# Strassen operand sums built by accumulating DMAs as heads finish, with a rescheduled gate start, embedding prefetch and final normalisation

A Trainium2 kernel in Tile, reviewed for correctness before it was run.

## The reference

~~~python
import math
import jax, jax.numpy as jnp
from jax import lax
import numpy as np
D_MODEL = 2048
BATCH = 1
SEQ = 1024
DEPTH = 1
D_MIX = D_MODEL
SB_HEADS = 8
SB_HEAD_DIM = 128
SB_WIDTH = SB_HEADS * SB_HEAD_DIM
DF_HEADS = 8
DF_QK_DIM = 64
DF_V_DIM = 2 * DF_QK_DIM
DF_WIDTH = DF_HEADS * DF_V_DIM
ROPE_DIM = DF_QK_DIM // 4
ROPE_THETA = 500000.0
PLE_DIM = 256
Q_BLOCK = 128
NORM_EPS = 1e-6
SUBLN_EPS = 1e-5
LAMBDA_STD = 0.1
IN_SIZES = (SB_WIDTH, SB_WIDTH, SB_WIDTH, SB_WIDTH,
            DF_HEADS * 2 * DF_QK_DIM, DF_HEADS * 2 * DF_QK_DIM,
            DF_WIDTH, DF_WIDTH)
IN_COLS = sum(IN_SIZES)
kernel_name = "hybrid_stickbreak_diffattn_ple"
def rmsnorm(x, g, eps=NORM_EPS):
    xf = x.astype(jnp.float32)
    y = xf * lax.rsqrt(jnp.mean(xf * xf, axis=-1, keepdims=True) + eps)
    return (y * g.astype(jnp.float32)).astype(x.dtype)
def partial_rope(x, pos):
    half = ROPE_DIM // 2
    inv_freq = ROPE_THETA ** (-jnp.arange(0, ROPE_DIM, 2, dtype=jnp.float32) / ROPE_DIM)
    ang = pos.astype(jnp.float32)[:, None] * inv_freq[None, :]
    cos = jnp.cos(ang)[:, None, None, :].astype(x.dtype)
    sin = jnp.sin(ang)[:, None, None, :].astype(x.dtype)
    x1 = x[..., :half]
    x2 = x[..., half:ROPE_DIM]
    rot = jnp.concatenate([x1 * cos - x2 * sin, x2 * cos + x1 * sin], axis=-1)
    return jnp.concatenate([rot, x[..., ROPE_DIM:]], axis=-1)
def stick_breaking_attention(q, k, v):
    B, S, H, Dh = q.shape
    nb = S // Q_BLOCK
    scale = Dh ** -0.5
    kpos = jnp.arange(S)
    qb = q.reshape(B, nb, Q_BLOCK, H, Dh).transpose(1, 0, 2, 3, 4)
    def block(args):
        qi, bi = args
        z = jnp.einsum('bqhd,bkhd->bhqk', qi, k).astype(jnp.float32) * scale
        qpos = bi * Q_BLOCK + jnp.arange(Q_BLOCK)
        mask = kpos[None, :] < qpos[:, None]
        log_not_beta = jnp.where(mask, -jax.nn.softplus(z), 0.0)
        later = lax.cumsum(log_not_beta, axis=3, reverse=True) - log_not_beta
        w = jnp.where(mask, jnp.exp(jax.nn.log_sigmoid(z) + later), 0.0)
        return jnp.einsum('bhqk,bkhd->bqhd', w.astype(v.dtype), v)
    out = lax.map(block, (qb, jnp.arange(nb)))
    return out.transpose(1, 0, 2, 3, 4).reshape(B, S, H, Dh)
def differential_attention(q, k, v, lam):
    B, S, H, _, dq = q.shape
    nb = S // Q_BLOCK
    scale = dq ** -0.5
    kpos = jnp.arange(S)
    qb = q.reshape(B, nb, Q_BLOCK, H, 2, dq).transpose(1, 0, 2, 3, 4, 5)
    def block(args):
        qi, bi = args
        s = jnp.einsum('bqhcd,bkhcd->bhcqk', qi, k).astype(jnp.float32) * scale
        qpos = bi * Q_BLOCK + jnp.arange(Q_BLOCK)
        mask = kpos[None, :] <= qpos[:, None]
        pr = jax.nn.softmax(jnp.where(mask, s, -jnp.inf), axis=-1)
        a = pr[:, :, 0] - lam * pr[:, :, 1]
        return jnp.einsum('bhqk,bkhd->bqhd', a.astype(v.dtype), v)
    out = lax.map(block, (qb, jnp.arange(nb)))
    return out.transpose(1, 0, 2, 3, 4).reshape(B, S, H, v.shape[-1])
def setup_inputs(seed: int = 0) -> dict:
    key = jax.random.key(seed)
    ks = jax.random.split(key, 16)
    f32 = jnp.float32
    nrm = lambda k, shape, scale: jax.random.normal(k, shape, f32) * scale
    return {
        "x": nrm(ks[0], (BATCH, SEQ, D_MODEL), 1.0),
        "p": nrm(ks[1], (DEPTH, BATCH, SEQ, PLE_DIM), 1.0),
        "norm_mix_g": 1.0 + nrm(ks[2], (DEPTH, D_MODEL), 0.02),
        "w_in": nrm(ks[3], (DEPTH, D_MODEL, IN_COLS), D_MODEL ** -0.5),
        "lambda_q1": nrm(ks[4], (DEPTH, DF_QK_DIM), LAMBDA_STD),
        "lambda_k1": nrm(ks[5], (DEPTH, DF_QK_DIM), LAMBDA_STD),
        "lambda_q2": nrm(ks[6], (DEPTH, DF_QK_DIM), LAMBDA_STD),
        "lambda_k2": nrm(ks[7], (DEPTH, DF_QK_DIM), LAMBDA_STD),
        "subln_g": 1.0 + nrm(ks[8], (DEPTH, DF_V_DIM), 0.02),
        "w_out": nrm(ks[9], (DEPTH, D_MIX, D_MODEL), D_MIX ** -0.5),
        "norm_ple_g": 1.0 + nrm(ks[10], (DEPTH, D_MODEL), 0.02),
        "w_ple_gate": nrm(ks[11], (DEPTH, D_MODEL, D_MODEL), D_MODEL ** -0.5),
        "w_ple_proj": nrm(ks[12], (DEPTH, PLE_DIM, D_MODEL), PLE_DIM ** -0.5),
        "norm_final_g": 1.0 + nrm(ks[13], (D_MODEL,), 0.02),
    }
def reference(x, p, norm_mix_g, w_in, lambda_q1, lambda_k1, lambda_q2, lambda_k2, subln_g,
              w_out, norm_ple_g, w_ple_gate, w_ple_proj, norm_final_g):
    B, S, _ = x.shape
    pos = jnp.arange(S)
    split_at = [int(v) for v in np.cumsum(IN_SIZES)[:-1]]
    h = x
    for i in range(DEPTH):
        lambda_init = 0.8 - 0.6 * math.exp(-0.3 * i)
        hn = rmsnorm(h, norm_mix_g[i])
        proj = hn @ w_in[i]
        sb_q, sb_k, sb_v, sb_g, df_q, df_k, df_v, df_g = jnp.split(proj, split_at, axis=-1)
        sb_shape = (B, S, SB_HEADS, SB_HEAD_DIM)
        sb_out = stick_breaking_attention(sb_q.reshape(sb_shape), sb_k.reshape(sb_shape),
                                          sb_v.reshape(sb_shape)).reshape(B, S, SB_WIDTH)
        qk_shape = (B, S, DF_HEADS, 2, DF_QK_DIM)
        dq = partial_rope(df_q.reshape(qk_shape), pos)
        dk = partial_rope(df_k.reshape(qk_shape), pos)
        lam = (jnp.exp(jnp.sum(lambda_q1[i] * lambda_k1[i]).astype(jnp.float32))
               - jnp.exp(jnp.sum(lambda_q2[i] * lambda_k2[i]).astype(jnp.float32))
               + lambda_init)
        df_out = differential_attention(dq, dk, df_v.reshape(B, S, DF_HEADS, DF_V_DIM), lam)
        df_out = rmsnorm(df_out, subln_g[i], SUBLN_EPS) * (1.0 - lambda_init)
        df_out = df_out.reshape(B, S, DF_WIDTH)
        mixed = jnp.concatenate([sb_out * jax.nn.silu(sb_g), df_out * jax.nn.silu(df_g)], axis=-1)
        h = h + mixed @ w_out[i]
        gate = jax.nn.sigmoid(rmsnorm(h, norm_ple_g[i]) @ w_ple_gate[i])
        h = h + gate * (p[i] @ w_ple_proj[i])
    return rmsnorm(h, norm_final_g)
_drawn_inputs = setup_inputs
def setup_inputs(seed=0):
    import zlib
    import numpy as np
    out = dict(_drawn_inputs(seed))
    spreads = {}
    factors = {'norm_mix_g': 3.93,
     'lambda_k1': 6.312,
     'lambda_q2': 6.707,
     'subln_g': 69.371,
     'norm_ple_g': 200.0,
     'norm_final_g': 21.283,
     'p': 3.172,
     'w_ple_gate': 4.517,
     'w_ple_proj': 3.175}
    for name, (base, spread) in spreads.items():
        noise = np.random.default_rng([zlib.crc32(name.encode()), seed]).standard_normal(out[name].shape)
        drawn = base * np.exp(spread * noise) if base else spread * noise
        out[name] = __import__('jax').numpy.asarray(drawn.astype(out[name].dtype))
    for name, factor in factors.items():
        out[name] = (out[name] * factor).astype(out[name].dtype)
    return out
~~~

## The kernel before

This version passed the check below.

Parts that the change does not touch are left out, as marked.

~~~python
import math
from collections import deque
from contextlib import ExitStack
from functools import partial
import numpy as np
import concourse.bass as bass
import concourse.tile as tile
from concourse import mybir
from concourse import bacc as _bacc
from concourse.bass_utils import run_bass_kernel_spmd
F32 = mybir.dt.float32
F32R = mybir.dt.float32r
BF16 = mybir.dt.bfloat16
AF = mybir.ActivationFunctionType
ALU = mybir.AluOpType
AX = mybir.AxisListType
P = 128
D = 2048
S = 1024
HALF = 512
NK = D // P
H = 8
SB_SCALE = 128.0 ** -0.5
DF_SCALE = 64.0 ** -0.5
ORDER1 = [*range(16)]
ORDER0 = [*range(8, 16), 0, 4, 1, 5, 2, 6, 3, 7]
EPS = 1e-6
SUB_EPS = 1e-5
GAPS, GAPD = 5, 6
LATS = 12, 14
LATD = 11, 20
NORM_LAT = 11
LAM0 = 0.8 - 0.6 * math.exp(0.0)
NEG = -1.0e30
def build(nc, tc, ap):
    with ExitStack() as ctx:
        _body(ctx, nc, tc, ap)
def _body(ctx, nc, tc, ap):
    PSUM = bass.MemoryType.PSUM
    const = ctx.enter_context(tc.tile_pool(name="const", bufs=1))
    xp = ctx.enter_context(tc.tile_pool(name="xp", bufs=1))
    wp = ctx.enter_context(tc.tile_pool(name="wp", bufs=2))
    ev = ctx.enter_context(tc.tile_pool(name="ev", bufs=1))
    pp = ctx.enter_context(tc.tile_pool(name="pp", bufs=2, space=PSUM))
    dram = ctx.enter_context(tc.tile_pool(name="dram", bufs=1, space=bass.MemoryType.DRAM))
    V, G, A, T = nc.vector, nc.gpsimd, nc.scalar, nc.tensor
    gvec = const.tile([P, 3, NK], F32, name="gvec", tag="gvec")
    nc.sync.dma_start(gvec, ap["gvec"])
    ident = const.tile([P, P], F32, name="ident", tag="ident")
    masks = const.tile([P, 2, P], BF16, name="masks", tag="masks")
    subg = const.tile([P, 1], F32, name="subg", tag="subg")
    lamv = ev.tile([P, 4, 64], F32, name="lamv", tag="sm", bufs=5)
    onesr = const.tile([P, P], F32R, name="onesr", tag="onesr")
    ones = onesr.bitcast(F32)
    G.memset(ones, 1.0 / P)
    eps6 = const.tile([P, 1], F32, name="eps6", tag="eps6")
    G.memset(eps6, EPS)
    eps5 = const.tile([P, 1], F32, name="eps5", tag="eps5")
    G.memset(eps5, SUB_EPS)
    lsum = const.tile([P, 2], F32, name="lsum", tag="lsum")
    lam = const.tile([P, 1], F32, name="lam", tag="lam")
    qzs = [const.tile([P, 2, HALF], F32R, name=f"qz{i}", tag=f"qz{i}") for i in range(2)]
# ... lines 63 to 70 left out
    lastadd, lastx, lastw, lastsig = [None], [None], [None], [None]
    def rstd_from(ms, scale, eps_t, eps, out, t):
        A.activation(out, ms, AF.Ln, bias=eps_t[:, 0:1], scale=scale)
        A.activation(out, out, AF.Exp, scale=-0.5)
# ... lines 75 to 77 left out
    class SumSq:
        def __init__(self, pool, tag, bufs=1, sq=("sq", 2)):
            self.sq = sq
            self.acc = pool.tile([P, HALF], F32, name="ssq", tag=tag, bufs=bufs)
            self.first = True
            self.tail = []
        def add(self, t, eng=G):
# ... lines 85 to 87 left out
            else:
                s = ev.tile([P, HALF], F32, name="sq", tag=self.sq[0], bufs=self.sq[1])
                A.activation(s, t, AF.Square)
                lastadd[0] = eng.tensor_tensor(self.acc, self.acc, s, op=ALU.add)
        def add_last(self, ts):
            for t in ts:
                s = ev.tile([P, HALF], F32, name="sq", tag="sq", bufs=2)
                A.activation(s, t, AF.Square)
                self.tail.append(s)
        def rstd(self, pool, tag):
            ps = pp.tile([P, HALF], F32, name="ssps", tag="t")
# ... lines 99 to 102 left out
            out = pool.tile([P, HALF], F32, name="rstd", tag=tag, bufs=1)
            rstd_from(ps, 1.0 / NK, eps6, EPS, out, self.acc)
            return out
    def split_scaled(kt, src, gcol, place=None):
        place = kt if place is None else place
        h = xp.tile([P, HALF], F32R, name=f"xh{kt}", tag=f"xh{place}")
        l = xp.tile([P, HALF], F32R, name=f"xl{kt}", tag=f"xl{place}")
        if gcol is None:
            lastx[0] = A.copy(h, src)
            V.tensor_tensor(l, src, h.bitcast(F32), op=ALU.subtract)
        else:
            lastx[0] = A.activation(h, src, AF.Copy, scale=gcol)
            V.scalar_tensor_tensor(l, src, gcol, h.bitcast(F32), op0=ALU.mult, op1=ALU.subtract)
        return h, l
    KT = [2 * pc + k2 + 8 * kh for pc in range(4) for k2 in range(2) for kh in range(2)]
    def wprep(wsrc, pc, by_halves=False):
        raw = wp.tile([P, 2, 2, 2, P], F32, name="wraw", tag="wraw", bufs=2)
        hi = wp.tile([P, 2, 2, 2, P], F32R, name="whi", tag="whi")
        lo = wp.tile([P, 2, 2, 2, P], F32R, name="wlo", tag="wlo")
        def part(o):
            lastw[0] = nc.sync.dma_start(raw[:, o], wsrc[pc][:, o])
            A.copy(hi[:, o], raw[:, o])
            V.tensor_tensor(lo[:, o], raw[:, o], hi[:, o].bitcast(F32), op=ALU.subtract)
        part(slice(0, 1 if by_halves else 2))
        return hi, lo, partial(part, slice(1, 2))
    class Stream:
        def __init__(self):
            units = [ap["w_in"][hd][i] for order in (ORDER1, ORDER0) for hd in order for i in range(2)]
            self.todo = deque((w, pc) for w in units for pc in range(4))
            self.ready = deque()
        def gates(self):
            units = [ap["w_gate"][u] for _ in range(2) for u in range(8)]
            self.todo = deque((w, pc) for w in units[:-1] for pc in range(4))
            self.prep()
        def prep(self, by_halves=False):
            hi, lo, second = wprep(*self.todo.popleft(), by_halves=by_halves)
            self.ready.append((hi, lo))
            return second
        def take(self):
            if not self.ready:
                self.prep()
            r = self.ready.popleft()
            if self.todo and len(self.ready) < 1:
                self.prep()
            return r
    class Side:
        def __init__(self):
            self.q = []
            self.now = 0
        def add(self, steps):
            self.q = sorted(self.q + [(self.now + t, fn) for t, fn in steps], key=lambda e: e[0])
        def tick(self):
# ... lines 155 to 159 left out
    def unit(X, acc=None, mid=None):
        if acc is None:
            acc = [pp.tile([P, HALF], F32, name=f"acc{c}", tag="acc", bufs=2) for c in range(2)]
        for pc in range(4):
# ... lines 164 to 166 left out
            for c in range(2):
                for j in range(4):
# ... lines 169 to 172 left out
                    T.matmul(acc[c], hi[:, k2, kh, c, :], xh, start=first, stop=False)
                    T.matmul(acc[c], hi[:, k2, kh, c, :], xl, start=False, stop=False)
                    T.matmul(acc[c], lo[:, k2, kh, c, :], xh, start=False, stop=last)
                    side.tick()
        return acc
    mixed_d = dram.tile([2, NK, P, HALF], F32, name="mixed_d", tag="mixed_d")
    comb_d = dram.tile([2, 4, 4, P, HALF], F32, name="comb_d", tag="comb_d")
    h_d = dram.tile([2, NK, P, HALF], F32, name="h_d", tag="h_d")
    part_d = dram.tile([8, P, HALF], F32, name="part_d", tag="part_d")
    half_d = dram.tile([2, NK, P, HALF], F32, name="half_d", tag="half_d")
    k_d = dram.tile([2 * H, P, 2 * HALF], F32R, name="k_d", tag="k_d")
    kl_d = dram.tile([H, P, HALF], F32R, name="kl_d", tag="kl_d")
    v_d = dram.tile([2 * H, P, 2 * HALF], F32R, name="v_d", tag="v_d")
    KA = [[(8 + i, 12 + i) for i in range(4)], [(i, 4 + i) for i in range(4)]]
    def combine(ph, i):
        a, b = KA[ph][i]
        if lastput[0] is not None:
            with tc.issue_after(lastput[0].ins):
                return combine_(ph, i, a, b)
        return combine_(ph, i, a, b)
    lastput = [None]
    def combine_(ph, i, a, b):
        t = []
        for src in (mixed_d[0, a], mixed_d[0, b], mixed_d[1, a], mixed_d[1, b]):
            x = ev.tile([P, HALF], F32, name="cmb", tag="xt", bufs=4)
            nc.sync.dma_start(x, src)
            t.append(x)
        a21, a22, a11, a12 = t
        G.tensor_tensor(a22, a21, a22, op=ALU.add)
        G.tensor_tensor(a21, a21, a11, op=ALU.subtract)
        G.tensor_tensor(a11, a22, a11, op=ALU.subtract)
        G.tensor_tensor(a12, a12, a11, op=ALU.subtract)
        for j, x in enumerate((a22, a11, a21, a12)):
            nc.sync.dma_start(comb_d[ph, j, i], x)
    def attention(at, pz, half, hd, q, qz, K, KL, VV, sg, vf):
        sb = hd < H
        nkey = HALF * len(K)
        nb = nkey // P
        ws = {}
# ... lines 212 to 215 left out
        def scores(c, rb):
            z = pz.tile([P, S], F32, name="z", tag="z")
            rs = slice(rb * P, rb * P + P)
            for ki, k in enumerate(K):
                c0 = min(rb * P, HALF - 256) if ki == 0 else 0
# ... lines 221 to 235 left out
            if rb == 3:
                zm = ev.tile([P, P], F32, name="zm", tag="zm", bufs=1)
# ... lines 238 to 241 left out
        def weights(rb, c):
# ... lines 243 to 245 left out
            if sb:
                pt = at.tile([P, S], F32, name="pt", tag="pt")
                bt = at.tile([P, S], F32, name="bt", tag="bt", bufs=3)
                st = at.tile([P, S], F32, name="st", tag="st")
# ... lines 250 to 255 left out
            mx = at.tile([P, 1], F32, name="mx", tag="mx", bufs=8)
            V.reduce_max(mx, z[:, vw], axis=AX.X, negate=True)
            et = at.tile([P, S], F32, name="et", tag="pt" if c else "bt", bufs=2 if c else 3)
            l = at.tile([P, 1], F32, name="l", tag="l", bufs=8)
# ... lines 260 to 269 left out
        def values():
            vps = pp.tile([P, 4, P], F32, name="vps", tag="t")
            for j in range(4):
                T.transpose(vps[:, j, :], vf[:, j * P:(j + 1) * P], ident)
            v = at.tile([P, 2, 4, P], F32R, name="v", tag="v")
# ... lines 275 to 279 left out
        def turn(pr, g):
            g0 = 2 * (pr + g)
            tp = pp.tile([P, 2, 2 * P], F32, name="tp", tag="t")
# ... lines 283 to 287 left out
            wh = at.tile([P, 2, 2 * P], F32R, name="awh", tag="awh")
            wl = at.tile([P, 2, 2 * P], F32R, name="awl", tag="awl")
            if g == 0:
                lead = at.tile([P, 2, P], F32R, name="lead", tag="lead")
# ... lines 292 to 300 left out
        def mix(pr, g):
            if g == 0:
                avs[pr] = pp.tile([P, 4, P], F32, name="av", tag="t")
            av4 = avs[pr]
            av = av4[:, 2:4, :].rearrange("p a b -> p (a b)")
            for j in range(2):
# ... lines 307 to 315 left out
                T.matmul(av, vv[:, 1, blk % 4, :], wh, start=False, stop=False)
                T.matmul(av, vv[:, 0, blk % 4, :], wl, start=False, stop=last)
            if not last:
                return
            ms_ = slice(pr * 2 * P, (pr + 1) * 2 * P)
            sm = ev.tile([P, 2, P], F32, name="sm", tag="sm", bufs=5)
            A.copy(sm[:, 1, :], av4[:, 3, :])
            V.reduce_sum(sm[:, 0, :], av4[:, 0:3, :].rearrange("p a b -> p b a"), axis=AX.X)
            av = sm.rearrange("p a b -> p (a b)")
            if sb:
                V.tensor_tensor(sg[:, ms_], av, sg[:, ms_], op=ALU.mult)
                if pr == 1:
                    nc.sync.dma_start(mixed_d[half, hd], sg)
                return
            sq = ev.tile([P, 2 * P], F32, name="sqv", tag="sm", bufs=5)
            A.activation(sq, av, AF.Square)
            V.scalar_tensor_tensor(sg[:, ms_], av, subg[:, 0:1], sg[:, ms_], op0=ALU.mult, op1=ALU.mult)
            sqh = ev.tile([P, 2 * P], F32R, name="sqh", tag="sm", bufs=5)
            sql = ev.tile([P, 2 * P], F32R, name="sql", tag="sm", bufs=5)
            A.copy(sqh, sq)
            V.tensor_tensor(sql, sq, sqh.bitcast(F32), op=ALU.subtract)
            sqs[pr] = sq, sqh, sql
        def norm(pr):
            ms_ = slice(pr * 2 * P, (pr + 1) * 2 * P)
            sq, sqh, sql = sqs[pr]
            msq = pp.tile([P, 2 * P], F32, name="msq", tag="t")
            T.matmul(msq, onesr, sqh, start=True, stop=False)
            T.matmul(msq, onesr, sql, start=False, stop=True)
            rs_ = ev.tile([P, 2 * P], F32, name="rsub", tag="sm", bufs=5)
            rstd_from(msq, 1.0, eps5, SUB_EPS, rs_, sq)
            V.tensor_tensor(sg[:, ms_], sg[:, ms_], rs_, op=ALU.mult)
            if pr == 1:
                nc.sync.dma_start(mixed_d[half, hd], sg)
        n0 = nb // 2
        n1 = n0 - 1
        if sb:
# ... lines 352 to 354 left out
        gap = GAPS if sb else GAPD
        last = t0 + gap * (n0 - 1)
        s3 = [last + 1 + 4 * c for c in range(len(s0))]
        t1 = s3[-1] + (LATS[half] if sb else LATD[half])
        steps = [(t, partial(weights, rb, c)) for rb, ts in enumerate((s0, s1, s2, s3)) for c, t in enumerate(ts)]
        steps.append((s1[-1] + 2, values))
        for pr, t, n in ((0, t0, n0), (1, t1, n1)):
            for g in range(n):
# ... lines 363 to 369 left out
    with tc.tile_pool(name="at", bufs=2) as at, tc.tile_pool(name="pz", bufs=2, space=PSUM) as pz:
        SWAP = [i + 8 if i < 8 else i - 8 if i < 16 else i for i in range(32)]
# ... lines 372 to 374 left out
        for half in (1, 0):
            tsl = slice(half * HALF, half * HALF + HALF)
            X = {}
            if half == 1:
# ... lines 379 to 381 left out
                for i in range(8):
# ... lines 383 to 385 left out
                    x2 = at.tile([P, 2, HALF], F32, name="x2", tag=("bt", "pt", "k2", "v2")[i % 4], bufs=(3, 2, 2, 2)[i % 4])
# ... lines 387 to 400 left out
            else:
                for kt in KT:
                    xt = ev.tile([P, HALF], F32, name="xt", tag="xt", bufs=4)
                    nc.sync.dma_start(xt, ap["xT"][kt * P:(kt + 1) * P, tsl])
                    X[kt] = split_scaled(kt, xt, gvec[:, 0, kt:kt + 1])
            cs = at.tile([P, 2, HALF], F32, name="cs", tag="cs", bufs=1)
            if half == 0:
                G.dma_start(cs, ap["rope"][:, :, tsl])
            for hd in (ORDER0, ORDER1)[half]:
                sb = hd < H
                def f32t(nm):
                    return ev.tile([P, HALF], F32, name=nm, tag="f", bufs=4)
# ... lines 413 to 416 left out
                if half == 1 and hd == 0:
# ... lines 418 to 436 left out
                    za = pz.tile([P, 2, HALF], F32, name="za", tag="z")
                    acc2 = unit(X, acc=[za[:, 0, :], za[:, 1, :]])
                rstd = rstds[half]
                q = at.tile([P, 2, HALF], F32R, name="q", tag="q")
                k = at.tile([P, 2, HALF + P], F32R, name="k", tag="k")
# ... lines 442 to 447 left out
                KL = None if sb else at.tile([P, 2, HALF], F32R, name="kl", tag="st")
# ... lines 449 to 483 left out
                sg = at.tile([P, HALF], F32, name="sg", tag="sg", bufs=3)
# ... lines 485 to 491 left out
                K = [k]
                VV = []
                if half == 1:
                    G.dma_start(k_d[hd].rearrange("p (a b) -> p a b", a=2), k[:, :, 0:HALF])
                    if not sb:
                        G.dma_start(kl_d[hd - H], KL[:, 0, :])
                else:
                    k2 = at.tile([P, 2, HALF], F32R, name="k2", tag="k2")
                    G.dma_start(k2.rearrange("p a b -> p (a b)"), k_d[hd])
                    if not sb:
                        G.dma_start(KL[:, 1, :], kl_d[hd - H])
                    v2 = at.tile([P, 2, 4, P], F32R, name="v2", tag="v2")
                    G.dma_start(v2.rearrange("p a b c -> p (a b c)"), v_d[hd])
                    K.append(k2)
                    VV.append(v2)
                side.add(attention(at, pz, half, hd, q, qz, K, KL, VV, sg, vf))
                if half == 1 and hd == H:
                    pin = lastw[0].ins
                    ss0 = SumSq(ev, "ssq")
                    for kt in range(NK):
                        xt = ev.tile([P, HALF], F32, name="xs", tag="xt", bufs=4)
                        with tc.issue_after(pin):
                            nc.sync.dma_start(xt, ap["xT"][kt * P:(kt + 1) * P, 0:HALF])
                        ss0.add(xt)
                if half == 1 and hd == H + 2:
                    rstds[0] = ss0.rstd(ev, "rstd0")
                if half == 0 and hd >= H:
                    for kt in (2 * (hd - H), 2 * (hd - H) + 1):
                        for hf in range(2):
                            with tc.issue_after(lastw[0].ins):
                                nc.sync.dma_start(h_d[hf, kt], ap["xT"][kt * P:(kt + 1) * P, hf * HALF:hf * HALF + HALF])
                if half == 0 and hd < H and hd:
                    n = ORDER0.index(hd) - H
                    combine(*((0, n - 1) if n < 5 else (1, n - 5)))
        h = {}
        hpair = {}
        rst = {}
        H1 = (None, None, "k2", "v2", "q", "k", "v", "cs")
        H0 = ("k2", "v2", "q", "bt", "bt", "bt", "pt", "pt")
        BUFS = {"cs": 1, "bt": 3}
        def pair(nm, tag, dt=F32, shape=(P, 2, HALF)):
            return at.tile(list(shape), dt, name=nm, tag=tag, bufs=BUFS.get(tag, 2))
        def rows2(nm, u):
            return ap[nm].rearrange("(a k p) t -> k p a t", a=2, p=P)[u]
        def gained(half, ch):
            A.activation(h[half, ch], h[half, ch], AF.Copy, scale=gvec[:, 2, ch:ch + 1])
        def final(half, ts, r, us, eng=V):
            o = slice(half * HALF + ts.start, half * HALF + ts.stop)
            for u in us:
# ... lines 541 to 555 left out
        def load_h(half, u):
            tag = (H0, H1)[half][u]
            with tc.issue_after(lastw[0].ins):
                if tag:
                    hp = pair(f"h{half}_{u}", tag)
                    nc.sync.dma_start(hp, h_d[half].rearrange("(a k) p t -> k p a t", a=2)[u])
                    hpair[half, u] = hp
                    hc = [hp[:, c, :] for c in range(2)]
                else:
                    hc = []
                    for c in range(2):
                        t = ev.tile([P, HALF], F32, name=f"h1_{u}_{c}", tag="f", bufs=4)
                        nc.sync.dma_start(t, h_d[half, u + 8 * c])
                        hc.append(t)
            for c in range(2):
                h[half, u + 8 * c] = hc[c]
        def embedding(half):
            for k in range(2):
                praw = ev.tile([P, HALF], F32, name="praw", tag="xt", bufs=4)
                nc.sync.dma_start(praw, ap["pT"][k * P:(k + 1) * P, half * HALF:half * HALF + HALF])
                A.copy(ph[:, k, :], praw)
                V.tensor_tensor(pl[:, k, :], praw, ph[:, k, :].bitcast(F32), op=ALU.subtract)
        plss = {}
        plws = {}
        def plew(half, u):
            wr = ev.tile([P, 2, 2, P], F32, name="pw", tag="xt", bufs=4)
            nc.sync.dma_start(wr, ap["w_pp"][u])
            wh = at.tile([P, 2, 2, P], F32R, name="pwh", tag="awh")
            wl = at.tile([P, 2, 2, P], F32R, name="pwl", tag="awl")
            A.copy(wh, wr)
            V.tensor_tensor(wl, wr, wh.bitcast(F32), op=ALU.subtract)
            plws[half, u] = wh, wl
        def ple(half, u):
            wh, wl = plws.pop((half, u))
            z = pz.tile([P, 2, HALF], F32, name="ple", tag="z")
            for c in range(2):
                for k in range(2):
                    T.matmul(z[:, c, :], wh[:, k, c, :], ph[:, k, :], start=k == 0, stop=False)
                    T.matmul(z[:, c, :], wh[:, k, c, :], pl[:, k, :], start=False, stop=False)
                    T.matmul(z[:, c, :], wl[:, k, c, :], ph[:, k, :], start=False, stop=k == 1)
            pls = pair("pls", "st")
            A.copy(pls, z)
            plss[half, u] = pls
        def gated(half, u, acc, rstd):
            pls = plss.pop((half, u))
            for c in range(2):
                ch = u + 8 * c
                gt = at.tile([P, HALF], F32, name="gt", tag="sg", bufs=3)
                V.tensor_tensor(gt, acc[c], rstd, op=ALU.mult)
                last_[0] = A.activation(gt, gt, AF.Sigmoid)
                V.tensor_tensor(gt, gt, pls[:, c, :], op=ALU.mult)
                last_[1] = V.tensor_tensor(h[half, ch], h[half, ch], gt, op=ALU.add)
                if u < 7:
                    s2.add(h[half, ch])
                    gained(half, ch)
        PLACE = {
# ... lines 612 to 619 left out
        XC = {}
        def load_operand(ph, nm, i):
# ... lines 622 to 626 left out
            if where == "x":
                hi = xp.tile([P, HALF], F32R, name=f"c{nm}h", tag=f"xh{t}")
                lo = xp.tile([P, HALF], F32R, name=f"c{nm}l", tag=f"xl{t}")
            else:
                hl = at.tile([P, 2, HALF], F32R, name=f"c{nm}", tag=t, bufs=2)
                hi, lo = hl[:, 0, :], hl[:, 1, :]
            raw = lo.bitcast(F32)
            nc.sync.dma_start(raw, src)
            def split():
                A.copy(hi, raw)
                V.tensor_tensor(lo, raw, hi.bitcast(F32), op=ALU.subtract)
                XC[nm, i] = hi, lo
            return split
        def operand(ph, nm, i):
            load_operand(ph, nm, i)()
        WRING = [("wp", "whi"), ("at", "bt"), ("wp", "wlo"), ("at", "bt"), ("wp", "whi"), ("at", "bt"), ("wp", "wlo"),
                 ("at", "st"), ("at", "cs"), ("at", "st")]
        wq = {}
        def put(o, ph, hf, ch):
            if ph:
                lastput[0] = G.dma_start(h_d[hf, ch], o, accum_op=ALU.add)
            else:
                lastput[0] = G.dma_start(half_d[hf, ch], o)
        def ftile():
            return ev.tile([P, HALF], F32, name="hc", tag="f", bufs=4)
        def product(u, ph, nm, o, start, tick=False):
            wh, wl = wq.pop((u, ph, nm))
            for k in range(4):
                xh, xl = XC[nm, k]
                w = slice(k * P, k * P + P)
                T.matmul(o, wh[:, w], xh, start=start and k == 0, stop=False, skip_group_check=True)
                T.matmul(o, wh[:, w], xl, start=False, stop=False, skip_group_check=True)
                T.matmul(o, wl[:, w], xh, start=False, stop=k == 3, skip_group_check=True)
                if tick:
                    side.tick()
        def wfirst(u):
            raw = wp.tile([P, 2, 4 * P], F32, name="wraw", tag="wraw", bufs=2)
            nc.sync.dma_start(raw, ap["w_out"][u, 0].rearrange("k p c f -> p k c f")[:, :, 0, :])
            hi = wp.tile([P, 2, 4 * P], F32R, name="wfh", tag="whi")
            lo = wp.tile([P, 2, 4 * P], F32R, name="wfl", tag="wlo")
# ... lines 667 to 675 left out
        for u in range(0, 8, 2):
            aa = [pp.tile([P, HALF], F32, name="pa", tag="acc", bufs=2) for _ in range(2)]
            for i in range(2):
                product(u + i, 0, "A11", aa[i], True, tick=True)
                s1 = ev.tile([P, HALF], F32, name="s1", tag="sq", bufs=2)
# ... lines 681 to 699 left out
        rawt = [wp.tile([P, 2, 4 * P], F32, name="wraw", tag="wraw", bufs=2) for _ in range(2)]
        B = {11: rawt[0][:, 0], 12: rawt[0][:, 1], 21: rawt[1][:, 0], 22: rawt[1][:, 1]}
        b22 = ev.tile([P, 4 * P], F32, name="b22", tag="ssq")
        UNITS = [(ph, u) for ph in range(2) for u in range(8)]
# ... lines 704 to 711 left out
        T_ = {}
        def diff(nm, tag, a, b):
            t = at.tile([P, 4 * P], F32, name=nm, tag=tag)
# ... lines 715 to 738 left out
        def whigh():
            i = len(wmade)
            if i == len(wtodo):
                return
            n, nm, fn = wtodo[i]
            src = fn()
            pool, tag = WRING[i % len(WRING)]
            if pool == "wp":
                t = wp.tile([P, 2, 4 * P], F32R, name="wpr", tag=tag)
            else:
                t = at.tile([P, 2, 4 * P], F32R, name="wpr", tag=tag, bufs=BUFS.get(tag, 2))
            A.copy(t[:, 0], src)
            wmade.append((src, t))
        def wlow():
            i = wlate[0]
            if i == len(wtodo):
                return
            wlate[0] += 1
            n, nm, _ = wtodo[i]
            src, t = wmade[i]
            wmade[i] = None
            V.tensor_tensor(t[:, 1], src, t[:, 0].bitcast(F32), op=ALU.subtract)
            ph, u = UNITS[n]
            wq[u, ph, nm] = t[:, 0], t[:, 1]
            if nm == "S4":
                wload(n + 2, 22)
        xq = deque()
        slot = [0]
        def prod(u, ph, nm, o, start):
# ... lines 768 to 770 left out
            wlow()
            if ph == 0 and u == 7:
                xq.extend((slot[0] + 2, load_operand(1, nm, i)) for i in range(4))
            if ph == 1 and u == 7 and nm != "S4":
# ... lines 775 to 778 left out
        GX = {}
        GP = {"A11": 0, "S2": 4, "A12": 8, "S4": 12}
        def gate_loads(nm):
# ... lines 782 to 784 left out
            for i, kt in enumerate(KT[GP[nm]:GP[nm] + 4]):
                place = PLACE[nm][i][1]
                hi = xp.tile([P, HALF], F32R, name=f"xh{kt}", tag=f"xh{place}")
                lo = xp.tile([P, HALF], F32R, name=f"xl{kt}", tag=f"xl{place}")
                raw = lo.bitcast(F32)
                nc.sync.dma_start(raw, h_d[1, kt])
                def split(kt=kt, hi=hi, lo=lo, raw=raw):
                    A.activation(hi, raw, AF.Copy, scale=gvec[:, 1, kt:kt + 1])
                    V.scalar_tensor_tensor(lo, raw, gvec[:, 1, kt:kt + 1], hi.bitcast(F32), op0=ALU.mult, op1=ALU.subtract)
# ... lines 794 to 802 left out
        for _ in range(4):
            whigh()
            if len(wmade) > 1:
                wlow()
        prev = None
        def rest_of(st_, first):
            u, ph, b, c, s1, u2 = st_
            nm, o_, t, hf, ch = ("A22", b, s1, 0, u) if first else ("S4", c, u2, 1, u + 8)
            prod(u, ph, nm, o_, False)
            o = ftile()
            V.tensor_tensor(o, o_, t, op=ALU.add)
            put(o, ph, hf, ch)
        for ph in range(2):
            for u in range(8):
                last = ph == 1 and u == 7
                r = {}
                for e in ((1, u), (1, u + 8), (0, u), (0, u + 8)) if ph else ():
                    r[e] = ev.tile([P, HALF], F32, name="hr", tag="xt", bufs=4)
                    nc.sync.dma_start(r[e], half_d[e])
                s1 = ev.tile([P, HALF], F32, name="s1", tag="sq", bufs=2)
                if ph:
                    a = pp.tile([P, HALF], F32, name="pa", tag="acc", bufs=2)
                    prod(u, ph, "A11", a, True)
                    A.copy(s1, a)
                    if prev:
                        rest_of(prev, True)
                else:
                    nc.sync.dma_start(s1, part_d[u])
                if ph == 0 and u % 3 == 2:
                    b, c = [pp.tile([P, HALF], F32, name="pb", tag="acc", bufs=2) for _ in range(2)]
                else:
                    bc = pz.tile([P, 2, HALF], F32, name="pbc", tag="z")
                    b, c = bc[:, 0, :], bc[:, 1, :]
                prod(u, ph, "S2", b, True)
                u2 = at.tile([P, HALF], F32, name="u2", tag="sg", bufs=3)
                V.tensor_tensor(u2, b, s1, op=ALU.add)
                if ph:
                    V.tensor_tensor(u2, u2, r[1, u + 8], op=ALU.add)
                def p2():
                    prod(u, ph, "A12", a, False)
                    o = ftile()
                    V.tensor_tensor(o, a, r[1, u], op=ALU.add)
                    put(o, ph, 1, u)
                if ph:
                    if prev:
                        rest_of(prev, False)
                    if not last:
                        p2()
                    prod(u, ph, "S1", c, True)
                else:
                    if prev:
                        rest_of(prev, True)
                    prod(u, ph, "S1", c, True)
                    if prev:
                        rest_of(prev, False)
                prod(u, ph, "S3", b, False)
                u3 = at.tile([P, HALF], F32, name="u3", tag="sg", bufs=3)
                V.tensor_tensor(u3, b, s1, op=ALU.add)
                if ph:
                    V.tensor_tensor(u3, u3, r[0, u + 8], op=ALU.add)
                o = ftile()
                V.tensor_tensor(o, c, u3, op=ALU.add)
                put(o, ph, 0, u + 8)
                if ph:
                    V.tensor_tensor(s1, s1, r[0, u], op=ALU.add)
                if last:
                    p2()
                prev = u, ph, b, c, s1, u2
                if ph == 0 and u == 1:
                    combine(1, 3)
                if ph == 0 and 1 <= u < 5:
                    for nm, i in (("A11", u - 1), ("A12", u - 1)):
                        xq.append((slot[0] + 3, load_operand(1, nm, i)))
        ph = pair("ph", "k", F32R)
        pl = pair("pl", "v", F32R)
        embedding(1)
        plew(1, 0)
        stream.gates()
        rest_of(prev, True)
        plew(1, 1)
        rest_of(prev, False)
        xq.extend((slot[0], fn) for fn in gate_loads("S4"))
        while xq and len(xq) > 8:
            xq.popleft()[1]()
        last_ = [None, None]
        X = GX
        ple(1, 0)
        ple(1, 1)
        for _ in range(len(xq) - 4):
            xq.popleft()[1]()
        plew(1, 2)
        s2 = SumSq(ev, "ssq")
        def xrest():
            while xq:
                xq.popleft()[1]()
        acc0 = unit(X, mid={2: xrest})
        man2.__exit__(None, None, None)
        ss1 = SumSq(ev, "rstd1")
        for u in range(8):
            load_h(1, u)
            for c in range(2):
                ss1.add(h[1, u + 8 * c])
        za = pz.tile([P, 2, HALF], F32, name="za", tag="z")
        rs = []
        acc1 = unit(X, acc=[za[:, 0, :], za[:, 1, :]], mid={3: lambda: rs.append(ss1.rstd(ev, "rstd0"))})
        rstd = rs[0]
        ss0 = SumSq(ev, "rstd1")
        gated(1, 0, acc0, rstd)
        gated(1, 1, acc1, rstd)
        for u in range(2, 8):
            ple(1, u)
            if u < 7:
                plew(1, u + 1)
            else:
                embedding(0)
                plew(0, 0)
            acc = unit(X)
            for v in ((0, 1), (2, 3), (4,), (5,), (6,), (7,))[u - 2]:
                load_h(0, v)
                for c in range(2):
                    ss0.add(h[0, v + 8 * c])
            gated(1, u, acc, rstd)
        X = {}
        for kt in KT:
            X[kt] = split_scaled(kt, h[0, kt], gvec[:, 1, kt:kt + 1])
        s2.add_last([h[1, 7], h[1, 15]])
        for u in range(8):
            ple(0, u)
            if u < 7:
                plew(0, u + 1)
            if u == 7:
                pls = plss[0, 7]
# ... lines 935 to 951 left out
        for pc in range(4):
            raw = wp.tile([P, 2, 2, 2, P], F32, name="wraw", tag="wraw", bufs=2)
            nc.sync.dma_start(raw, ap["w_gate"][7][pc])
            for k2 in range(2):
                kk = 2 * pc + k2
                if kk < 2:
                    hl = [ev.tile([P, 2, 2, P], F32R, name=f"wz{kk}_{i}", tag="f", bufs=4) for i in range(2)]
# ... lines 959 to 964 left out
        Q = HALF // 2
        for tq in range(2):
            ts = slice(tq * Q, tq * Q + Q)
            acc = [pp.tile([P, Q], F32, name=f"acq{c}", tag="acc", bufs=2) for c in range(2)]
# ... lines 969 to 977 left out
            ms = pp.tile([P, Q], F32, name="ssps", tag="t")
            T.matmul(ms, ones, s2.acc[:, ts], start=True, stop=False)
            for c in range(2):
                t = h[0, 7 + 8 * c][:, ts]
                gt = at.tile([P, Q], F32, name="gt", tag="sg", bufs=3)
                V.tensor_tensor(gt, acc[c], rstd[:, ts], op=ALU.mult)
                sgi = A.activation(gt, gt, AF.Sigmoid)
                V.tensor_tensor(gt, gt, pls[:, c, ts], op=ALU.mult)
                V.tensor_tensor(t, t, gt, op=ALU.add)
                s = ev.tile([P, Q], F32, name="sq", tag="sq", bufs=2)
                V.tensor_tensor(s, t, t, op=ALU.mult)
                T.matmul(ms, ones, s, start=False, stop=c == 1)
            with tc.issue_after(sgi.ins):
                A.preload_act_table_set("natural_log_exp_and_others")
            r2 = ev.tile([P, Q], F32, name="r2", tag="sm", bufs=5)
            r3 = ev.tile([P, Q], F32, name="r3", tag="sm", bufs=5)
            rstd_from(ms, 1.0 / NK, eps6, EPS, r2, r3)
            if tq == 0:
                final(0, ts, r2, range(8), eng=G)
            else:
                final(0, ts, r2, (0, 1, 2), eng=G)
                final(0, ts, r2, (3, 7, 4, 5, 6))
def _layout(x, p, norm_mix_g, w_in, lambda_q1, lambda_k1, lambda_q2, lambda_k2, subln_g,
            w_out, norm_ple_g, w_ple_gate, w_ple_proj, norm_final_g):
    c = np.ascontiguousarray
# ... lines 1003 to 1009 left out
    a["w_gate"] = wsq(w_ple_gate)
    a["w_pp"] = c(w_ple_proj[0].reshape(2, P, 2, 8, P).transpose(3, 1, 0, 2, 4))
    a["gvec"] = c(np.stack([g.reshape(NK, P).T for g in (norm_mix_g[0], norm_ple_g[0], norm_final_g)], axis=1))
    a["subg"] = c(subln_g.reshape(P, 1))
# ... lines 1014 to 1034 left out
def kernel(**inputs):
    arrays = _layout(**{k: np.asarray(v) for k, v in inputs.items()})
    nc = _bacc.Bacc("TRN2", target_bir_lowering=False, num_devices=1, dynamic_dma_scratch_size=4096)
    aps = {k: nc.dram_tensor(k, v.shape, mybir.dt.from_np(v.dtype), kind="ExternalInput").ap() for k, v in arrays.items()}
    aps["out"] = nc.dram_tensor("out_0_dram", (D, S), F32, kind="ExternalOutput").ap()
# ... lines 1040 to 1047 left out
~~~

## The change

The Winograd sums S1 to S4 of the mixed activations are no longer made by a separate load, combine and store pass. Each finished head writes or accumulates its contribution straight into `comb_d`, and S4 is kept with the opposite sign, which the S4 weights cancel. Half 0 can then run its heads in plain order. The gate phase also prefetches its weights and embeddings earlier, runs three units before it needs the row norm, and spreads the residual loads through those units.

~~~diff
--- before.py
+++ after.py
@@ -22,9 +22,9 @@
 H = 8
 SB_SCALE = 128.0 ** -0.5
 DF_SCALE = 64.0 ** -0.5
 ORDER1 = [*range(16)]
-ORDER0 = [*range(8, 16), 0, 4, 1, 5, 2, 6, 3, 7]
+ORDER0 = [*range(8, 16), *range(8)]
 EPS = 1e-6
 SUB_EPS = 1e-5
 GAPS, GAPD = 5, 6
 LATS = 12, 14
@@ -114,17 +114,23 @@
             lastx[0] = A.activation(h, src, AF.Copy, scale=gcol)
             V.scalar_tensor_tensor(l, src, gcol, h.bitcast(F32), op0=ALU.mult, op1=ALU.subtract)
         return h, l
     KT = [2 * pc + k2 + 8 * kh for pc in range(4) for k2 in range(2) for kh in range(2)]
-    def wprep(wsrc, pc, by_halves=False):
+    def wprep(wsrc, pc, by_halves=False, later=False):
         raw = wp.tile([P, 2, 2, 2, P], F32, name="wraw", tag="wraw", bufs=2)
         hi = wp.tile([P, 2, 2, 2, P], F32R, name="whi", tag="whi")
         lo = wp.tile([P, 2, 2, 2, P], F32R, name="wlo", tag="wlo")
+        def split(o):
+            A.copy(hi[:, o], raw[:, o])
+            V.tensor_tensor(lo[:, o], raw[:, o], hi[:, o].bitcast(F32), op=ALU.subtract)
         def part(o):
             lastw[0] = nc.sync.dma_start(raw[:, o], wsrc[pc][:, o])
-            A.copy(hi[:, o], raw[:, o])
-            V.tensor_tensor(lo[:, o], raw[:, o], hi[:, o].bitcast(F32), op=ALU.subtract)
+            if later:
+                return
+            split(o)
         part(slice(0, 1 if by_halves else 2))
+        if later:
+            return hi, lo, partial(split, slice(0, 2))
         return hi, lo, partial(part, slice(1, 2))
     class Stream:
         def __init__(self):
             units = [ap["w_in"][hd][i] for order in (ORDER1, ORDER0) for hd in order for i in range(2)]
@@ -132,11 +138,11 @@
             self.ready = deque()
         def gates(self):
             units = [ap["w_gate"][u] for _ in range(2) for u in range(8)]
             self.todo = deque((w, pc) for w in units[:-1] for pc in range(4))
-            self.prep()
-        def prep(self, by_halves=False):
-            hi, lo, second = wprep(*self.todo.popleft(), by_halves=by_halves)
+            return self.prep(later=True)
+        def prep(self, **kw):
+            hi, lo, second = wprep(*self.todo.popleft(), **kw)
             self.ready.append((hi, lo))
             return second
         def take(self):
             if not self.ready:
@@ -183,28 +189,29 @@
     k_d = dram.tile([2 * H, P, 2 * HALF], F32R, name="k_d", tag="k_d")
     kl_d = dram.tile([H, P, HALF], F32R, name="kl_d", tag="kl_d")
     v_d = dram.tile([2 * H, P, 2 * HALF], F32R, name="v_d", tag="v_d")
     KA = [[(8 + i, 12 + i) for i in range(4)], [(i, 4 + i) for i in range(4)]]
-    def combine(ph, i):
-        a, b = KA[ph][i]
-        if lastput[0] is not None:
-            with tc.issue_after(lastput[0].ins):
-                return combine_(ph, i, a, b)
-        return combine_(ph, i, a, b)
-    lastput = [None]
-    def combine_(ph, i, a, b):
-        t = []
-        for src in (mixed_d[0, a], mixed_d[0, b], mixed_d[1, a], mixed_d[1, b]):
-            x = ev.tile([P, HALF], F32, name="cmb", tag="xt", bufs=4)
-            nc.sync.dma_start(x, src)
-            t.append(x)
-        a21, a22, a11, a12 = t
-        G.tensor_tensor(a22, a21, a22, op=ALU.add)
-        G.tensor_tensor(a21, a21, a11, op=ALU.subtract)
-        G.tensor_tensor(a11, a22, a11, op=ALU.subtract)
-        G.tensor_tensor(a12, a12, a11, op=ALU.subtract)
-        for j, x in enumerate((a22, a11, a21, a12)):
-            nc.sync.dma_start(comb_d[ph, j, i], x)
+    def mixed(half, hd, t):
+        ph, second, i = (0 if hd >= H else 1), hd % H >= 4, hd % 4
+        S1, S2, S3, S4 = [comb_d[ph, j, i] for j in range(4)]
+        if half == 1 or second:
+            nc.sync.dma_start(mixed_d[half, hd], t)
+        if half == 1:
+            n = ev.tile([P, HALF], F32, name="neg", tag="xt", bufs=4)
+            A.activation(n, t, AF.Copy, scale=-1.0)
+            if second:
+                G.dma_start(S4, n, accum_op=ALU.add)
+            else:
+                for d in (S2, S3, S4):
+                    nc.sync.dma_start(d, n)
+            return
+        if second:
+            G.dma_start(S1, t, accum_op=ALU.add)
+        else:
+            nc.sync.dma_start(S1, t)
+            G.dma_start(S3, t, accum_op=ALU.add)
+        G.dma_start(S2, t, accum_op=ALU.add)
+        G.dma_start(S4, t, accum_op=ALU.add)
     def attention(at, pz, half, hd, q, qz, K, KL, VV, sg, vf):
         sb = hd < H
         nkey = HALF * len(K)
         nb = nkey // P
@@ -324,9 +331,9 @@
             av = sm.rearrange("p a b -> p (a b)")
             if sb:
                 V.tensor_tensor(sg[:, ms_], av, sg[:, ms_], op=ALU.mult)
                 if pr == 1:
-                    nc.sync.dma_start(mixed_d[half, hd], sg)
+                    mixed(half, hd, sg)
                 return
             sq = ev.tile([P, 2 * P], F32, name="sqv", tag="sm", bufs=5)
             A.activation(sq, av, AF.Square)
             V.scalar_tensor_tensor(sg[:, ms_], av, subg[:, 0:1], sg[:, ms_], op0=ALU.mult, op1=ALU.mult)
@@ -344,9 +351,9 @@
             rs_ = ev.tile([P, 2 * P], F32, name="rsub", tag="sm", bufs=5)
             rstd_from(msq, 1.0, eps5, SUB_EPS, rs_, sq)
             V.tensor_tensor(sg[:, ms_], sg[:, ms_], rs_, op=ALU.mult)
             if pr == 1:
-                nc.sync.dma_start(mixed_d[half, hd], sg)
+                mixed(half, hd, sg)
         n0 = nb // 2
         n1 = n0 - 1
         if sb:
             s0, s1, s2, t0 = [0], [3], [7], 14
@@ -504,12 +511,13 @@
                     G.dma_start(v2.rearrange("p a b c -> p (a b c)"), v_d[hd])
                     K.append(k2)
                     VV.append(v2)
                 side.add(attention(at, pz, half, hd, q, qz, K, KL, VV, sg, vf))
-                if half == 1 and hd == H:
+                if half == 1 and 1 <= hd < 5:
                     pin = lastw[0].ins
-                    ss0 = SumSq(ev, "ssq")
-                    for kt in range(NK):
+                    if hd == 1:
+                        ss0 = SumSq(ev, "ssq")
+                    for kt in range(4 * hd - 4, 4 * hd):
                         xt = ev.tile([P, HALF], F32, name="xs", tag="xt", bufs=4)
                         with tc.issue_after(pin):
                             nc.sync.dma_start(xt, ap["xT"][kt * P:(kt + 1) * P, 0:HALF])
                         ss0.add(xt)
@@ -519,11 +527,8 @@
                     for kt in (2 * (hd - H), 2 * (hd - H) + 1):
                         for hf in range(2):
                             with tc.issue_after(lastw[0].ins):
                                 nc.sync.dma_start(h_d[hf, kt], ap["xT"][kt * P:(kt + 1) * P, hf * HALF:hf * HALF + HALF])
-                if half == 0 and hd < H and hd:
-                    n = ORDER0.index(hd) - H
-                    combine(*((0, n - 1) if n < 5 else (1, n - 5)))
         h = {}
         hpair = {}
         rst = {}
         H1 = (None, None, "k2", "v2", "q", "k", "v", "cs")
@@ -568,19 +573,29 @@
                         nc.sync.dma_start(t, h_d[half, u + 8 * c])
                         hc.append(t)
             for c in range(2):
                 h[half, u + 8 * c] = hc[c]
-        def embedding(half):
+        praws = []
+        def embedding_load(half, tags):
             for k in range(2):
-                praw = ev.tile([P, HALF], F32, name="praw", tag="xt", bufs=4)
+                praw = ev.tile([P, HALF], F32, name="praw", tag=tags[k][0], bufs=tags[k][1])
                 nc.sync.dma_start(praw, ap["pT"][k * P:(k + 1) * P, half * HALF:half * HALF + HALF])
+                praws.append(praw)
+        def embedding():
+            for k in range(2):
+                praw = praws.pop(0)
                 A.copy(ph[:, k, :], praw)
                 V.tensor_tensor(pl[:, k, :], praw, ph[:, k, :].bitcast(F32), op=ALU.subtract)
         plss = {}
         plws = {}
+        pws = {}
+        def plew_load(half, u):
+            pws[half, u] = ev.tile([P, 2, 2, P], F32, name="pw", tag="xt", bufs=4)
+            nc.sync.dma_start(pws[half, u], ap["w_pp"][u])
         def plew(half, u):
-            wr = ev.tile([P, 2, 2, P], F32, name="pw", tag="xt", bufs=4)
-            nc.sync.dma_start(wr, ap["w_pp"][u])
+            if (half, u) not in pws:
+                plew_load(half, u)
+            wr = pws.pop((half, u))
             wh = at.tile([P, 2, 2, P], F32R, name="pwh", tag="awh")
             wl = at.tile([P, 2, 2, P], F32R, name="pwl", tag="awl")
             A.copy(wh, wr)
             V.tensor_tensor(wl, wr, wh.bitcast(F32), op=ALU.subtract)
@@ -592,9 +607,9 @@
                 for k in range(2):
                     T.matmul(z[:, c, :], wh[:, k, c, :], ph[:, k, :], start=k == 0, stop=False)
                     T.matmul(z[:, c, :], wh[:, k, c, :], pl[:, k, :], start=False, stop=False)
                     T.matmul(z[:, c, :], wl[:, k, c, :], ph[:, k, :], start=False, stop=k == 1)
-            pls = pair("pls", "st")
+            pls = pair("pls", "pt" if half == 1 and u == 2 else "st")
             A.copy(pls, z)
             plss[half, u] = pls
         def gated(half, u, acc, rstd):
             pls = plss.pop((half, u))
@@ -643,11 +658,11 @@
                  ("at", "st"), ("at", "cs"), ("at", "st")]
         wq = {}
         def put(o, ph, hf, ch):
             if ph:
-                lastput[0] = G.dma_start(h_d[hf, ch], o, accum_op=ALU.add)
+                G.dma_start(h_d[hf, ch], o, accum_op=ALU.add)
             else:
-                lastput[0] = G.dma_start(half_d[hf, ch], o)
+                G.dma_start(half_d[hf, ch], o)
         def ftile():
             return ev.tile([P, HALF], F32, name="hc", tag="f", bufs=4)
         def product(u, ph, nm, o, start, tick=False):
             wh, wl = wq.pop((u, ph, nm))
@@ -746,9 +761,12 @@
             if pool == "wp":
                 t = wp.tile([P, 2, 4 * P], F32R, name="wpr", tag=tag)
             else:
                 t = at.tile([P, 2, 4 * P], F32R, name="wpr", tag=tag, bufs=BUFS.get(tag, 2))
-            A.copy(t[:, 0], src)
+            if nm == "S4":
+                A.activation(t[:, 0], src, AF.Copy, scale=-1.0)
+            else:
+                A.copy(t[:, 0], src)
             wmade.append((src, t))
         def wlow():
             i = wlate[0]
             if i == len(wtodo):
@@ -756,9 +774,12 @@
             wlate[0] += 1
             n, nm, _ = wtodo[i]
             src, t = wmade[i]
             wmade[i] = None
-            V.tensor_tensor(t[:, 1], src, t[:, 0].bitcast(F32), op=ALU.subtract)
+            if nm == "S4":
+                V.scalar_tensor_tensor(t[:, 1], src, -1.0, t[:, 0].bitcast(F32), op0=ALU.mult, op1=ALU.subtract)
+            else:
+                V.tensor_tensor(t[:, 1], src, t[:, 0].bitcast(F32), op=ALU.subtract)
             ph, u = UNITS[n]
             wq[u, ph, nm] = t[:, 0], t[:, 1]
             if nm == "S4":
                 wload(n + 2, 22)
@@ -814,10 +835,12 @@
             put(o, ph, hf, ch)
         for ph in range(2):
             for u in range(8):
                 last = ph == 1 and u == 7
+                if last:
+                    embedding_load(1, (("rstd0", 1), ("rstd1", 1)))
                 r = {}
-                for e in ((1, u), (1, u + 8), (0, u), (0, u + 8)) if ph else ():
+                for e in ((1, u + 8), (1, u), (0, u + 8), (0, u)) if ph else ():
                     r[e] = ev.tile([P, HALF], F32, name="hr", tag="xt", bufs=4)
                     nc.sync.dma_start(r[e], half_d[e])
                 s1 = ev.tile([P, HALF], F32, name="s1", tag="sq", bufs=2)
                 if ph:
@@ -837,8 +860,10 @@
                 u2 = at.tile([P, HALF], F32, name="u2", tag="sg", bufs=3)
                 V.tensor_tensor(u2, b, s1, op=ALU.add)
                 if ph:
                     V.tensor_tensor(u2, u2, r[1, u + 8], op=ALU.add)
+                if last:
+                    plew_load(1, 0)
                 def p2():
                     prod(u, ph, "A12", a, False)
                     o = ftile()
                     V.tensor_tensor(o, a, r[1, u], op=ALU.add)
@@ -865,60 +890,73 @@
                 put(o, ph, 0, u + 8)
                 if ph:
                     V.tensor_tensor(s1, s1, r[0, u], op=ALU.add)
                 if last:
+                    gate0 = stream.gates()
                     p2()
+                    plew_load(1, 1)
+                    plew_load(1, 2)
                 prev = u, ph, b, c, s1, u2
-                if ph == 0 and u == 1:
-                    combine(1, 3)
                 if ph == 0 and 1 <= u < 5:
                     for nm, i in (("A11", u - 1), ("A12", u - 1)):
                         xq.append((slot[0] + 3, load_operand(1, nm, i)))
         ph = pair("ph", "k", F32R)
         pl = pair("pl", "v", F32R)
-        embedding(1)
+        embedding()
         plew(1, 0)
-        stream.gates()
         rest_of(prev, True)
+        gate0()
         plew(1, 1)
         rest_of(prev, False)
         xq.extend((slot[0], fn) for fn in gate_loads("S4"))
-        while xq and len(xq) > 8:
-            xq.popleft()[1]()
         last_ = [None, None]
         X = GX
         ple(1, 0)
+        plew(1, 2)
         ple(1, 1)
         for _ in range(len(xq) - 4):
             xq.popleft()[1]()
-        plew(1, 2)
+        ple(1, 2)
         s2 = SumSq(ev, "ssq")
+        ss1 = SumSq(ev, "rstd1")
         def xrest():
             while xq:
                 xq.popleft()[1]()
-        acc0 = unit(X, mid={2: xrest})
+        def residual(u):
+            if u < 8:
+                load_h(1, u)
+            if u:
+                for c in range(2):
+                    ss1.add(h[1, u - 1 + 8 * c])
+        acc0 = unit(X, mid={2: xrest, 3: partial(residual, 0)})
+        za = pz.tile([P, 2, HALF], F32, name="za", tag="z")
+        acc1 = unit(X, acc=[za[:, 0, :], za[:, 1, :]], mid={i: partial(residual, i + 1) for i in range(4)})
         man2.__exit__(None, None, None)
-        ss1 = SumSq(ev, "rstd1")
-        for u in range(8):
-            load_h(1, u)
-            for c in range(2):
-                ss1.add(h[1, u + 8 * c])
-        za = pz.tile([P, 2, HALF], F32, name="za", tag="z")
+        zb = pz.tile([P, 2, HALF], F32, name="zb", tag="z")
         rs = []
-        acc1 = unit(X, acc=[za[:, 0, :], za[:, 1, :]], mid={3: lambda: rs.append(ss1.rstd(ev, "rstd0"))})
+        def norm1():
+            residual(8)
+            rs.append(ss1.rstd(ev, "rstd0"))
+        def more():
+            residual(6)
+            residual(7)
+        acc2 = unit(X, acc=[zb[:, 0, :], zb[:, 1, :]], mid={0: partial(residual, 5), 1: more, 3: norm1})
         rstd = rs[0]
         ss0 = SumSq(ev, "rstd1")
         gated(1, 0, acc0, rstd)
+        plew(1, 3)
         gated(1, 1, acc1, rstd)
-        for u in range(2, 8):
+        gated(1, 2, acc2, rstd)
+        for u in range(3, 8):
+            acc = unit(X)
             ple(1, u)
             if u < 7:
                 plew(1, u + 1)
             else:
-                embedding(0)
+                embedding_load(0, (("xt", 4), ("xt", 4)))
+                embedding()
                 plew(0, 0)
-            acc = unit(X)
-            for v in ((0, 1), (2, 3), (4,), (5,), (6,), (7,))[u - 2]:
+            for v in ((0, 1), (2, 3), (4, 5), (6,), (7,))[u - 3]:
                 load_h(0, v)
                 for c in range(2):
                     ss0.add(h[0, v + 8 * c])
             gated(1, u, acc, rstd)
@@ -986,18 +1024,17 @@
                 V.tensor_tensor(t, t, gt, op=ALU.add)
                 s = ev.tile([P, Q], F32, name="sq", tag="sq", bufs=2)
                 V.tensor_tensor(s, t, t, op=ALU.mult)
                 T.matmul(ms, ones, s, start=False, stop=c == 1)
+            if tq:
+                final(0, slice(0, Q), r2, range(8))
             with tc.issue_after(sgi.ins):
                 A.preload_act_table_set("natural_log_exp_and_others")
             r2 = ev.tile([P, Q], F32, name="r2", tag="sm", bufs=5)
             r3 = ev.tile([P, Q], F32, name="r3", tag="sm", bufs=5)
-            rstd_from(ms, 1.0 / NK, eps6, EPS, r2, r3)
-            if tq == 0:
-                final(0, ts, r2, range(8), eng=G)
-            else:
-                final(0, ts, r2, (0, 1, 2), eng=G)
-                final(0, ts, r2, (3, 7, 4, 5, 6))
+            with tc.high_priority(offset=400):
+                rstd_from(ms, 1.0 / NK, eps6, EPS, r2, r3)
+        final(0, ts, r2, range(8))
 def _layout(x, p, norm_mix_g, w_in, lambda_q1, lambda_k1, lambda_q2, lambda_k2, subln_g,
             w_out, norm_ple_g, w_ple_gate, w_ple_proj, norm_final_g):
     c = np.ascontiguousarray
     def wsq(w):
~~~

## The check

The check is the build for the chip, then a run in the instruction-level simulator with its race detector on. The run must end, and the outputs must be finite and agree with the reference within bounds. The ways it can end:

A. it passes
B. a data race: two accesses to the same memory (SBUF, PSUM or DRAM) that nothing orders, a PSUM bank conflict among them
C. a semaphore race: a wait that different increments can meet, or an increment or clear that is not ordered with a wait and can change what the wait sees
D. deadlock or hang: instructions wait on each other for ever, whether the build finds the cycle, the simulator stops, or the run times out
E. NaN or inf turns up in an output or on the way
F. wrong values: finite, but they differ from the reference by more than the check allows
G. a read of memory that was never written or still holds another tile's data, or an access out of bounds
H. the build refuses the kernel: no space, an operand or instruction that the hardware rules do not allow, or a check of the builder such as low-precision accumulation
I. the chip stops the program with an error

## The review, before the run

**Winograd sums.** The old pass stored S1=a21+a22, S2=a21+a22−a11, S3=a21−a11 and S4=a12−S2. In `mixed`, the half-1 first head writes −a11 to S2, S3 and S4, and the half-1 second head adds −a12 to S4. The half-0 first head writes S1 and adds a21 to S3, S2 and S4. The half-0 second head adds a22 to S1, S2 and S4.

The result is S1, S2 and S3 as before, and S4=−a11−a12+a21+a22, the exact negative of the old value. `whigh` makes `t[:, 0]` from −src and `wlow` forms `src * -1.0 - hi`, so the S4 product is unchanged. Indices agree with `KA`: `ph` is 0 for hd>=8, and `i` is hd%4.

**First write before accumulate.** ORDER1 is 0..15 and ORDER0 is now 8..15 then 0..7. For every `i` the plain writes precede the accumulates by at least four heads. a21 is no longer stored in `mixed_d`; among the visible code only the deleted `combine_` read it, and none of the seven products takes A21.

**DRAM ordering.** This place deserves the least trust: S4 receives one write and three accumulates, S2 one write and two. All are slices of the pool tile `comb_d`, so the framework tracks write-after-write and the later operand read. The passing version already accumulates into `h_d` after an SP write, and makes a Pool DMA read `k_d` after a Pool DMA wrote it. The last head's accumulates come out of ticks in the first product loop. Phase-1 sums are loaded only from ph 0, u=7.

**Tag `xt`, 4 slots.** Each `neg` tile dies after its DMAs. In the last product trip four `r` tiles are live. `plew_load(1, 0)` follows the `u2` add that frees `r[1, u + 8]`, now loaded first. The next two loads follow `p2`, when all `r` tiles are dead, giving three live `pw`.

**Tag `ssq`, 1 slot.** `ss0` now lives from hd 1 to hd 10 of half 1. The half-1 norm is already needed at hd 0 by `rstd = rstds[half]`. `b22` and `s2` come later.

**Tags `rstd0` and `rstd1`, 1 slot each.** Half-0 projection is over when the two `praw` tiles take them. `embedding()` consumes both before `ss1` first writes, in `residual(1)`.

**Gate weights.** `prep(later=True)` issues only the raw DMA; `gate0()` writes hi and lo before `unit` reads them. Four `whigh` and three `wlow` run ahead and each `prod` does one more `wlow`. Three products remain (A12, A22, S4) when `gates()` is called, so every read of the two `wraw` tiles is already behind it. The ring's last `whi` tile feeds the S4 product, issued after `gate0()`, but `whi` has two slots and the product of the other tile (A12) is issued before it.

**Gate units.** `acc0` uses two `acc` banks, and `za` and `zb` use the two `z` tiles. The z tiles of `ple(1, 0..2)` are freed by `A.copy(pls, z)`. Three `pls` are live: two in `st`, one in `pt`, which `h0_6` and `h0_7` need only later. `plew(1, 2)` comes after `ple(1, 0)`, so the two `awh` slots suffice.

**Residual count.** `residual(0..8)` is called once each: 0 in acc0, 1 to 4 in acc1, 5, 6+7 and 8 in acc2. That loads eight pairs and adds eight pairs before `rstd`. The half-0 list indexed `u - 3` loads 0 to 7 once. `xrest` at pc 2 still precedes pc 3's operands.

**Tail.** At tq=1 `final(0, slice(0, Q), r2, ...)` runs before `r2` is rebound, and the last call uses the second `ts` and `r2`. Raising the priority of `rstd_from` cannot pass its data dependencies on `ms`.

**Numerics and space.** Negation is exact, the sums use the same terms in another order, and accumulation is F32. No new tag or larger tile appears. Residual doubt is in parts not shown: other users of `rstd0`, `rstd1` or `pt`, the scope of `man2`, and callers of `prep`.

Chances: A 77%, B 6%, C 2%, D 5%, E 1%, F 4%, G 2%, H 3%, I 0%.

Forecast: A

## The result

The version passed the check. It also gave the right result on a Trainium2 chip.

## Which parts matter

Each of these was run through the same check:

- the change without its part at lines 187 to 525 (from `def combine(ph, i):`) of the kernel before: produced NaN or inf ("NonfiniteError: comb_d_89 has 65536 nan elements, 100%")

## Why

The version passed the check, and a Trainium2 chip gave the right result, so every suspicion below ended well. The run with a part left out shows that the pieces belong together; it does not single out the ordering.

**Contents of `comb_d`.** The half-1 first head writes −a11 to S2, S3 and S4 (`for d in (S2, S3, S4):`), and the half-1 second head adds −a12 to S4. The half-0 first head writes a21 to S1 and adds it to S3, S2 and S4. The half-0 second head adds a22 to S1, S2 and S4.

Apart from rounding in a different order of addition, S1 to S3 match the old pass, and S4 is the negative of the old S4. Both halves of the S4 weight are negated: `A.activation(t[:, 0], src, AF.Copy, scale=-1.0)` and `V.scalar_tensor_tensor(t[:, 1], src, -1.0, ...)`. Negating only the high part would leave a low part of about 2·src and finite wrong values (not run).

**Order in DRAM.** In program order each plain write comes before the accumulates on the same slice, and S4 then takes three accumulates. The DMA page of the Trainium skill says that nothing holds the bytes between an accumulate's read and its write, so each must wait for the earlier one's completion. `comb_d` is a pool tile, so the framework's dependency tracking adds those waits. Without them an addend could be lost (not run). The race detector raised no objection.

**The run with a part left out.** Without the hunks at lines 187 to 525, `combine` and its calls in the head loop return, but the later `combine(1, 3)` stays deleted. With `ORDER0` now ending in `*range(8)`, n equals hd for hd 1 to 7. The calls are therefore `combine(0, 0)` to `combine(0, 3)`, then `combine(1, 0)` to `combine(1, 2)`.

`comb_d[1, j, 3]` is then never written. The tool reported "comb_d_89 has 65536 nan elements, 100%", and 65536 is 128·512, one such slice. The message does not print the index, so the exact slice is inferred. The negated S4 weights would also have met a positive S4, but the run ended on the NaN.

**Row-sum accumulator.** `range(4 * hd - 4, 4 * hd)` for hd 1 to 4 covers chunks 0 to 15 once, before `ss0.rstd(ev, "rstd0")` at hd 10.

**Slots of `xt`.** Four `r` tiles fill the tag in the last trip. `plew_load(1, 0)` stands after the `u2` add, the last reader of `r[1, u + 8]`. The other two loads stand after `p2()`, when all four are finished.

**Gate weights.** `gates()` issues only the raw load. At that point three products remain and `wlow` runs three ahead, so the `wraw` tiles have no reader left. `gate0()` writes both parts before `unit` uses them.

**Three outputs of `ple`.** The first two hold both `st` slots until `gated(1, 0)` and `gated(1, 1)`, which stand after the third unit. The third goes to `pt`. In `st` it would have waited for a release that needs `rs[0]`, produced inside that third unit. Whether that would stall or deadlock was not run.

**Tail.** `final(0, slice(0, Q), r2, range(8))` is called before `r2` is bound again, so the first Q tokens of half 0 get their own norm.

The evidence does not test the slot choices, the sign change or the DRAM order one at a time, and the parts of the kernel left out were not read.

## On a chip

This version also gave the right result on a Trainium2 chip, so for that run the question is closed. The DMA page says that accumulates on the same bytes can lose a write when nothing orders them; one good run does not prove that every order holds, so the tracked waits and the race detector remain the stronger ground for `comb_d`.

## The review in hindsight

The forecast was right. The deciding step was the algebra over the four head kinds together with the sign: "The result is S1, S2 and S3 as before, and S4=−a11−a12+a21+a22, the exact negative of the old value", followed by checking that both `whigh` and `wlow` negate. The slot counts for `xt` and `pls` and the count of `residual` calls closed several other doubts with numbers; the review left its doubt about the parts not shown open.

One step was weaker than it reads. For the place given least trust, the review offered as precedent that the earlier version "already accumulates into `h_d` after an SP write". That covers an accumulate after a plain write. In the code shown, each `h_d` chunk takes one accumulate, while S4 takes three, so accumulate after accumulate had no precedent there. What covers it is the framework's tracking of writes to one tile, which the review also named.

The remark that plain writes come first "by at least four heads" describes distance in the code, which is not by itself an order between DMAs.

## What to carry to other kernels

When a load, combine and store pass becomes accumulating DMAs, list for every destination slice the one plain write and each accumulate, and find what orders every neighbouring pair, accumulate after accumulate included. Check that every index of the buffer is still written: in the run with a part left out, a restored loop met a deleted call, and 65536 elements came back NaN. If a stored sign flips, follow it through both the high and low parts of the operand that cancels it.
